# A change to a kernel

A Trainium2 kernel in Tile. Each change is traced through the code before it is run; then its result is given, and at the end why.

## The reference

~~~python
import numpy as np
def setup_inputs():
    batch, n_heads, seq_t, seq_s, channels = 8, 12, 512, 512, 64
    return {
        "x": np.random.randn(batch, n_heads, seq_t, channels).astype(np.float32),
        "y": np.random.randn(batch, n_heads, seq_s, channels).astype(np.float32),
    }
def reference(x: np.ndarray, y: np.ndarray) -> np.ndarray:
    return np.einsum('bhtc,bhsc->bhts', x, y).astype(np.float32)
import numpy as _np_drawn
_drawn = setup_inputs
def setup_inputs():
    _np_drawn.random.seed(105514959)
    return _drawn()
~~~

## The kernel

This version passes the check below.

~~~python
from contextlib import ExitStack
import concourse.bass as bass
import concourse.tile as tile
from concourse import bass_utils, mybir
from concourse._compat import with_exitstack
@with_exitstack
def kernel_body(
    ctx: ExitStack,
    tc: tile.TileContext,
    x: bass.AP,
    y: bass.AP,
    out: bass.AP,
):
    nc = tc.nc
    B, H, T, C = x.shape
    _, _, S, _ = y.shape
    P = 128
    G = 16
    Q = P // G
    R = T // Q
    NG = B * H // G
    NH = 2 * NG
    V = G // 4
    K = 8
    E = R // K
    D = 32
    SLOTS = 5
    fp32 = mybir.dt.float32
    bf16 = mybir.dt.bfloat16
    u32 = mybir.dt.uint32
    COPY = mybir.ActivationFunctionType.Copy
    assert C == 2 * D and S == T and R == 2 * D and Q * V == D
    xv = x.rearrange("b h t c -> (b h t c)").rearrange("(g p n) -> g p n", p=P, n=R * C)
    yv = y.rearrange("b h t c -> (b h t c)").rearrange("(g p n) -> g p n", p=P, n=R * C)
    ov = out.rearrange("b h t s -> (b h t s)").rearrange(
        "(o u h q n) -> o h q u n", u=2, h=V, q=Q * E, n=K * S
    )
    const = ctx.enter_context(tc.tile_pool(name="const", bufs=1))
    kept = ctx.enter_context(tc.tile_pool(name="kept", bufs=NG - 1))
    slots = ctx.enter_context(tc.tile_pool(name="slots", bufs=SLOTS))
    tpool = ctx.enter_context(tc.tile_pool(name="tpool", bufs=2))
    pmpool = ctx.enter_context(tc.tile_pool(name="pmpsum", bufs=2, space=bass.MemoryType.PSUM))
    loaded, inputs, mixed, made = {}, {}, {}, {}
    zeroed = [const.tile([P, K * E * D], u32, name=f"xb{half}") for half in range(2)]
    in_front = [nc.vector, nc.gpsimd, nc.vector, nc.scalar]
    def copy(engine, dst, src):
        if engine is nc.scalar:
            nc.scalar.activation(dst, src, COPY)
        else:
            engine.tensor_copy(dst, src)
    def slot():
        return slots.tile([P, K * S], fp32, name="slot")
    def load(n):
        loaded[n] = slot()
        nc.sync.dma_start(loaded[n], (yv if n % 2 else xv)[n // 2])
    def compress(n):
        src = loaded.pop(n)
        g = n // 2
        if n % 2 == 0:
            xk = kept.tile([P, R, C], bf16)
            nc.scalar.activation(xk.rearrange("p r c -> p (r c)"), src, COPY)
            inputs[g] = xk
            return
        ys = src.rearrange("p (r c) -> p r c", c=C)
        for half in range(2):
            yb = kept.tile([P, R // 2 * D], u32, name=f"yb{half}", bufs=NG - 1 + half)
            yv2 = yb.bitcast(bf16).rearrange("p (j c w) -> p j w c", j=R // 2, w=2)
            for ch in range(2):
                copy(
                    in_front[2 * half + ch],
                    yv2[ch * 64:(ch + 1) * 64],
                    ys[half * 64:(half + 1) * 64, :, ch * D:(ch + 1) * D].rearrange(
                        "p (j w) c -> p j w c", w=2
                    ),
                )
            mixed[2 * g + half] = yb
    def mix(i, engine, part):
        g, half = divmod(i, 2)
        ch, u = divmod(part, 2)
        lo = half * 64 + u * D
        xv2 = zeroed[half].bitcast(bf16).rearrange("p (k e c u) -> p k e c u", k=K, e=E, u=2)
        copy(
            engine,
            xv2[part * D:(part + 1) * D, :, :, :, u],
            inputs[g][lo:lo + D, :, ch * D:(ch + 1) * D].rearrange("p (e k) c -> p k e c", k=K),
        )
    def transposes(i):
        xb, yb = zeroed[i % 2], mixed.pop(i)
        xT = tpool.tile([P, K * D * E], u32)
        nc.vector.transpose(
            xT.rearrange("p (k r e) -> p k e r", k=K, e=E),
            xb.rearrange("p (k e c) -> p k e c", k=K, e=E),
        )
        yT = tpool.tile([P, D * R // 2], u32)
        nc.vector.transpose(
            yT.rearrange("p (r j) -> p j r", r=D), yb.rearrange("p (j c) -> p j c", c=D)
        )
        made[i] = (xT.bitcast(bf16).rearrange("p (k h m) -> p k h m", k=K, h=V), yT.bitcast(bf16))
    def result(o, otf):
        i, h = divmod(o, V)
        xT, yT = made[i]
        ot = otf.rearrange("p (r s) -> p r s", s=S)
        for k in range(0, K, 4):
            pm = pmpool.tile([P, 4, S], fp32)
            for j in range(4):
                nc.tensor.matmul(
                    pm[:, j, :], xT[:, k + j, h, :], yT[:, h * S:(h + 1) * S], start=True, stop=True
                )
            copy(nc.scalar, ot[:, k:k + 4, :], pm)
        nc.sync.dma_start(ov[i, h], otf)
    def prepare(i):
        if i < NH:
            transposes(i)
        if i + 1 < NH:
            for part in range(4):
                mix(i + 1, nc.vector, part)
    with tc.manual_schedule():
        for g in range(SLOTS):
            load(g)
        for half, engine, part in ((0, nc.vector, 256), (1, nc.gpsimd, 128)):
            for k in range(0, K * E * D, part):
                engine.memset(zeroed[half][:, k:k + part], 0.0)
        front = []
        for n in range(2 * NG):
            if n == 11:
                result(3, slot())
            compress(n)
            mix(n // 4, nc.gpsimd, n % 4)
            if n == 4:
                transposes(0)
            if n < 5:
                load(n + SLOTS)
            elif n in (6, 8):
                load(n // 2 + 7)
            elif n < 10:
                front.append(slot())
            if n > 7 and n < 11:
                result(n - 8, front[n - 8])
            if n == 9:
                transposes(1)
        prepare(2)
        for o in range(V, V * NH):
            result(o, slot())
            if o % V == V - 1:
                prepare(o // V + 2)
_INS = ['x', 'y']
_OUTS = [((8, 12, 512, 512), 'float32')]
def kernel(**inputs):
    import numpy as _np
    import concourse.bacc as _bacc
    import concourse.tile as _tile
    from concourse import mybir as _mybir
    from concourse.bass_utils import run_bass_kernel_spmd as _run
    nc = _bacc.Bacc("TRN2", target_bir_lowering=False, num_devices=1)
    arrays, args = {}, []
    for name in _INS:
        a = _np.ascontiguousarray(inputs[name])
        if a.dtype.kind in "iu":
            a = a.astype(_np.int64)
        arrays[f"in_{name}_dram"] = a
        args.append(nc.dram_tensor(f"in_{name}_dram", a.shape, _mybir.dt.from_np(a.dtype), kind="ExternalInput").ap())
    for i, (shape, dtype) in enumerate(_OUTS):
        dt = _mybir.dt.from_np(_np.dtype(dtype))
        args.append(nc.dram_tensor(f"out_{i}_dram", shape, dt, kind="ExternalOutput").ap())
    with _tile.TileContext(nc) as tc:
        kernel_body(tc, *args)
    r = _run(nc, [arrays], core_ids=[0])
    got = tuple(r.results[0][f"out_{i}_dram"] for i in range(len(_OUTS)))
    return got[0]
~~~

## The check

Each version is built for the chip and then run in the instruction-level simulator with its race detector on. The run must end, and the outputs must be finite and agree with the reference within bounds. A version can fail by a data race, a semaphore race, a deadlock, NaN or inf, wrong values, a read of memory that it has not written, or a refusal by the build. The simulator fills memory that was never written with NaN and refuses most reads of bytes that still belong to an earlier tile. Tile gives a tile its slot at its first write; tiles of one tag take their slots in the order in which the code first writes them, while other ready work may be reordered; a deadlock over slots is found when the kernel is built.

## Change 1, to the kernel above

~~~diff
--- before.py
+++ after.py
@@ -35,36 +35,81 @@
     ov = out.rearrange("b h t s -> (b h t s)").rearrange(
         "(o u h q n) -> o h q u n", u=2, h=V, q=Q * E, n=K * S
     )
-    const = ctx.enter_context(tc.tile_pool(name="const", bufs=1))
-    kept = ctx.enter_context(tc.tile_pool(name="kept", bufs=NG - 1))
-    slots = ctx.enter_context(tc.tile_pool(name="slots", bufs=SLOTS))
-    tpool = ctx.enter_context(tc.tile_pool(name="tpool", bufs=2))
-    pmpool = ctx.enter_context(tc.tile_pool(name="pmpsum", bufs=2, space=bass.MemoryType.PSUM))
-    loaded, inputs, mixed, made = {}, {}, {}, {}
-    zeroed = [const.tile([P, K * E * D], u32, name=f"xb{half}") for half in range(2)]
-    in_front = [nc.vector, nc.gpsimd, nc.vector, nc.scalar]
-    def copy(engine, dst, src):
-        if engine is nc.scalar:
-            nc.scalar.activation(dst, src, COPY)
-        else:
-            engine.tensor_copy(dst, src)
+    sb = ctx.enter_context(tc.tile_pool(name="sb", bufs=1))
+    ps = ctx.enter_context(tc.tile_pool(name="ps", bufs=1, space=bass.MemoryType.PSUM))
+    slots = [sb.tile([P, K * S], fp32, name=f"slot{i}") for i in range(SLOTS)]
+    xks = [sb.tile([P, R, C], bf16, name=f"xk{i}") for i in range(NG - 1)]
+    ybs = [[sb.tile([P, R // 2 * D], u32, name=f"yb{h}{i}") for i in range(NG - 1 + h)] for h in range(2)]
+    xbs = [sb.tile([P, K * E * D], u32, name=f"xb{half}") for half in range(2)]
+    xTs = [sb.tile([P, K * D * E], u32, name=f"xT{i}") for i in range(2)]
+    yTs = [sb.tile([P, D * R // 2], u32, name=f"yT{i}") for i in range(2)]
+    pms = [ps.tile([P, 4, S], fp32, name=f"pm{i}") for i in range(2)]
+    engines = {"act": nc.scalar, "dve": nc.vector, "pool": nc.gpsimd, "pe": nc.tensor, "sp": nc.sync}
+    sems, ticks, known, snaps, writer, readers = {}, {}, {e: {} for e in engines}, {}, {}, {}
+    def need(name, points):
+        best = {}
+        for p, v in points:
+            if known[name].get(p, 0) < v:
+                best[p] = max(best.get(p, 0), v)
+        for p, v in list(best.items()):
+            if any(snaps[q, w].get(p, 0) >= v for q, w in best.items() if q != p):
+                del best[p]
+        for p, v in best.items():
+            engines[name].wait_ge(sems[p], v)
+            known[name][p] = v
+            for q, w in snaps[p, v].items():
+                known[name][q] = max(known[name].get(q, 0), w)
+    def emit(name, make, reads=(), writes=(), dma=None):
+        points = [writer[r] for r in (*reads, *writes) if r in writer]
+        points += [v for w in writes for v in readers.get(w, ())]
+        need(name, [v for v in points if dma is not None or v[0] != name])
+        p, step = (name, 1) if dma is None else (f"dma{dma}", 16)
+        if p not in sems:
+            sems[p] = tc.alloc_semaphore(p)
+        make().then_inc(sems[p], step)
+        at = (p, ticks.get(p, 0) + step)
+        ticks[p] = at[1]
+        snaps[at] = {**known[name], p: at[1]}
+        if dma is None:
+            snaps[at][name] = at[1]
+        for r in reads:
+            readers.setdefault(r, []).append(at)
+        for w in writes:
+            writer[w], readers[w] = at, []
+    made_slots, loaded, later = [], {}, []
+    in_front = ["dve", "pool", "dve", "act"]
+    def copy(name, dst, src, reads, writes):
+        emit(
+            name,
+            lambda: nc.scalar.activation(dst, src, COPY)
+            if name == "act"
+            else engines[name].tensor_copy(dst, src),
+            reads,
+            writes,
+        )
     def slot():
-        return slots.tile([P, K * S], fp32, name="slot")
+        made_slots.append(len(made_slots) % SLOTS)
+        return made_slots[-1]
     def load(n):
-        loaded[n] = slot()
-        nc.sync.dma_start(loaded[n], (yv if n % 2 else xv)[n // 2])
+        i = loaded[n] = slot()
+        emit(
+            "sp",
+            lambda: nc.sync.dma_start(slots[i], (yv if n % 2 else xv)[n // 2]),
+            writes=[("slot", i)],
+            dma=i,
+        )
     def compress(n):
-        src = loaded.pop(n)
+        i = loaded.pop(n)
         g = n // 2
         if n % 2 == 0:
-            xk = kept.tile([P, R, C], bf16)
-            nc.scalar.activation(xk.rearrange("p r c -> p (r c)"), src, COPY)
-            inputs[g] = xk
+            xk = g % (NG - 1)
+            dst = xks[xk].rearrange("p r c -> p (r c)")
+            copy("act", dst, slots[i], [("slot", i)], [("xk", xk)])
             return
-        ys = src.rearrange("p (r c) -> p r c", c=C)
+        ys = slots[i].rearrange("p (r c) -> p r c", c=C)
         for half in range(2):
-            yb = kept.tile([P, R // 2 * D], u32, name=f"yb{half}", bufs=NG - 1 + half)
-            yv2 = yb.bitcast(bf16).rearrange("p (j c w) -> p j w c", j=R // 2, w=2)
+            b = g % (NG - 1 + half)
+            yv2 = ybs[half][b].bitcast(bf16).rearrange("p (j c w) -> p j w c", j=R // 2, w=2)
             for ch in range(2):
                 copy(
                     in_front[2 * half + ch],
@@ -72,60 +117,97 @@
                     ys[half * 64:(half + 1) * 64, :, ch * D:(ch + 1) * D].rearrange(
                         "p (j w) c -> p j w c", w=2
                     ),
+                    [("slot", i)],
+                    [("yb", half, b, ch)],
                 )
-            mixed[2 * g + half] = yb
-    def mix(i, engine, part):
+    def mix(i, name, part):
         g, half = divmod(i, 2)
         ch, u = divmod(part, 2)
         lo = half * 64 + u * D
-        xv2 = zeroed[half].bitcast(bf16).rearrange("p (k e c u) -> p k e c u", k=K, e=E, u=2)
+        xk = g % (NG - 1)
+        xv2 = xbs[half].bitcast(bf16).rearrange("p (k e c u) -> p k e c u", k=K, e=E, u=2)
         copy(
-            engine,
+            name,
             xv2[part * D:(part + 1) * D, :, :, :, u],
-            inputs[g][lo:lo + D, :, ch * D:(ch + 1) * D].rearrange("p (e k) c -> p k e c", k=K),
+            xks[xk][lo:lo + D, :, ch * D:(ch + 1) * D].rearrange("p (e k) c -> p k e c", k=K),
+            [("xk", xk)],
+            [("xb", half, part)],
         )
     def transposes(i):
-        xb, yb = zeroed[i % 2], mixed.pop(i)
-        xT = tpool.tile([P, K * D * E], u32)
-        nc.vector.transpose(
-            xT.rearrange("p (k r e) -> p k e r", k=K, e=E),
-            xb.rearrange("p (k e c) -> p k e c", k=K, e=E),
-        )
-        yT = tpool.tile([P, D * R // 2], u32)
-        nc.vector.transpose(
-            yT.rearrange("p (r j) -> p j r", r=D), yb.rearrange("p (j c) -> p j c", c=D)
-        )
-        made[i] = (xT.bitcast(bf16).rearrange("p (k h m) -> p k h m", k=K, h=V), yT.bitcast(bf16))
-    def result(o, otf):
+        g, half = divmod(i, 2)
+        b = g % (NG - 1 + half)
+        emit(
+            "dve",
+            lambda: nc.vector.transpose(
+                xTs[half].rearrange("p (k r e) -> p k e r", k=K, e=E),
+                xbs[half].rearrange("p (k e c) -> p k e c", k=K, e=E),
+            ),
+            [("xb", half, part) for part in range(4)],
+            [("xT", half)],
+        )
+        emit(
+            "dve",
+            lambda: nc.vector.transpose(
+                yTs[half].rearrange("p (r j) -> p j r", r=D),
+                ybs[half][b].rearrange("p (j c) -> p j c", c=D),
+            ),
+            [("yb", half, b, ch) for ch in range(2)],
+            [("yT", half)],
+        )
+    def products(o, k):
         i, h = divmod(o, V)
-        xT, yT = made[i]
-        ot = otf.rearrange("p (r s) -> p r s", s=S)
+        xT = xTs[i % 2].bitcast(bf16).rearrange("p (k h m) -> p k h m", k=K, h=V)
+        yT = yTs[i % 2].bitcast(bf16)
+        for j in range(4):
+            last = nc.tensor.matmul(
+                pms[k // 4][:, j, :], xT[:, k + j, h, :], yT[:, h * S:(h + 1) * S],
+                start=True, stop=True,
+            )
+        return last
+    def store(o, s):
+        i, h = divmod(o, V)
+        name = "act" if o % 4 == 3 else "sp"
+        emit(
+            name,
+            lambda: engines[name].dma_start(ov[i, h], slots[s]),
+            reads=[("slot", s)],
+            dma=s,
+        )
+    def result(o, s):
+        ot = slots[s].rearrange("p (r s) -> p r s", s=S)
         for k in range(0, K, 4):
-            pm = pmpool.tile([P, 4, S], fp32)
-            for j in range(4):
-                nc.tensor.matmul(
-                    pm[:, j, :], xT[:, k + j, h, :], yT[:, h * S:(h + 1) * S], start=True, stop=True
-                )
-            copy(nc.scalar, ot[:, k:k + 4, :], pm)
-        nc.sync.dma_start(ov[i, h], otf)
+            pm = k // 4
+            half = o // V % 2
+            emit("pe", lambda: products(o, k), [("xT", half), ("yT", half)], [("pm", pm)])
+            copy("act", ot[:, k:k + 4, :], pms[pm], [("pm", pm)], [("slot", s)])
+            if k == 0:
+                while later:
+                    store(*later.pop())
+        if o % 4 == 3:
+            later.append((o, s))
+        else:
+            store(o, s)
     def prepare(i):
         if i < NH:
             transposes(i)
         if i + 1 < NH:
             for part in range(4):
-                mix(i + 1, nc.vector, part)
-    with tc.manual_schedule():
+                mix(i + 1, "dve", part)
+    with tc.tile_critical():
         for g in range(SLOTS):
             load(g)
-        for half, engine, part in ((0, nc.vector, 256), (1, nc.gpsimd, 128)):
-            for k in range(0, K * E * D, part):
-                engine.memset(zeroed[half][:, k:k + part], 0.0)
+        for half, name in enumerate(("dve", "pool")):
+            emit(
+                name,
+                lambda: engines[name].memset(xbs[half], 0.0),
+                writes=[("xb", half, part) for part in range(4)],
+            )
         front = []
         for n in range(2 * NG):
             if n == 11:
                 result(3, slot())
             compress(n)
-            mix(n // 4, nc.gpsimd, n % 4)
+            mix(n // 4, "pool", n % 4)
             if n == 4:
                 transposes(0)
             if n < 5:
@@ -143,6 +225,9 @@
             result(o, slot())
             if o % V == V - 1:
                 prepare(o // V + 2)
+        store(*later.pop())
+        for i, name in enumerate(("sp", "pool", "dve", "pe", "act")):
+            need(name, [(f"dma{i}", ticks[f"dma{i}"])])
 _INS = ['x', 'y']
 _OUTS = [((8, 12, 512, 512), 'float32')]
 def kernel(**inputs):
~~~

### Trace

1. Hunks in order.
- Pools become fixed tiles, one tag each: `slots` ×5, `xks` ×5, `ybs` 5+6, `xbs`, `xTs`, `yTs`, `pms` ×2 (4 banks each).
- `need` and `emit` add manual semaphores: one per compute engine (step 1), one per slot `dma0..dma4` (step 16). `need` drops points with `v[0] == name` for non-DMA instructions.
- `slot` returns a round-robin index; `load`, `compress`, `mix`, `transposes` declare read and write keys.
- `products` issues four matmuls; `store` uses "act" when `o % 4 == 3` and is deferred through `later`.
- `manual_schedule` becomes `tile_critical`; one memset per `xbs` half; five final waits.

2. Constants. P=128, G=16, Q=8, R=64, NG=6, NH=12, V=4, K=8, E=8, D=32. Space per partition: slots 5×16 KiB = 80, xks 5×8 = 40, ybs 11×4 = 44, xbs 16, xTs 16, yTs 8; total 204 KiB = 208,896 bytes. The usable size is about 208 KiB = 212,992 bytes. The old pools gave the same tiles: 81,920 + 40,960 + 45,056 + 16,384 + 16,384 + 8,192 = 208,896. It fits. PSUM holds 2×4 = 8 banks.

3. Slot sequence. Loads 0..4 take slots 0..4; at n=0..4 loads 5..9 take slots 0..4, each after `compress(n)` read it. n=5: front[0]=slot 0 (load 5 just compressed). n=6: load 10 into slot 1. n=7: front[1]=slot 2. n=8: load 11 into slot 3, `result(0, 0)`. n=9: front[2]=slot 4, `result(1, 2)`. n=10: `result(2, 4)`. n=11: `result(3, 0)`. Does any write hit an unread load? Every slot is handed out after its compress was traced, and `readers` supplies the wait for a writer on another engine. o=4 takes slot 1, whose load 10 was compressed at n=10. The values are placed correctly.

4. Deferred store. `result(3, 0)` appends (3,0); o=4 (slot 1) flushes it after its k=0 copy, long before slot 0 is reused at o=8. The last, o=47, goes out through `store(*later.pop())`. Since `dma` is set, the filter keeps the same-engine point, so ACT waits on its own tick before its `dma_start`. The key ("slot", s) keeps only the k=4 copy as writer; the Trainium skill (PSUM page) gives the ScalarE queue as strict FIFO, and the tick value of the k=4 copy counts the k=0 copy too. No store reads early.

5. DMA semaphores. Can two DMAs on one slot be in flight together? A load waits for the slot's writer and readers. A store waits for the ACT copy, which waited for the earlier DMA of that slot, either as writer or as reader. The chain is serial, so each multiple of 16 means one finished DMA. For slot 0, SP issues load 5 after waiting on the ACT tick of compress 0, which followed `dma0 >= 16`; SP and ACT issuing on one semaphore stay ordered the same way. The final five waits cover each last store.

6. PE. `then_inc` sits on the last of four matmuls; matmuls complete in order. `pms[0]` is rewritten only after the ACT reader's tick, and ACT reads only after the PE tick, so no bank is shared at one time. Each `pms[..][:, j, :]` is one bank with `start=True`. `transposes(i+2)` overwrites `xT`/`yT` after the PE readers of i, traced before `prepare`. Closed.

7. Kept buffers. `xks[0]` is rewritten at n=10 (g=5). Its readers are mix(0) at n=0..3 and mix(1) at n=4..7 on pool, both traced earlier and waited for. `ybs[0][0]` is rewritten at n=11; its reader `transposes(0)` was at n=4. ch=1 on pool waits for DVE; ch=0 on DVE gets no wait, a same-engine write after read far apart. mix(2) at n=8..11 overwrites `xbs[0]` after `transposes(0)`, with a wait on DVE.

8. The same-engine filter. `need(name, [v for v in points if dma is not None or v[0] != name])` removes every DVE→DVE, ACT→ACT and pool→pool wait that Tile used to place. Does a same-engine read after write occur? At n=4, `transposes(0)` on DVE reads `ybs[0][0]` ch=0, written by DVE at n=1, and the zero lanes of `xbs[0]` from the DVE memset. Transitive cover: pool mix(0, part 0) waits on the DVE memset tick (dve=1), so the memset is covered through the pool wait. The DVE yb write at n=1 is dve tick 2. Pool's known DVE value through mix(0,3) is still 1: pool's yb copy writes a different key (ch=1), and ACT's ticks at that time carry no DVE value. Nothing makes DVE wait for dve ≥ 2 before the yT transpose reads those bytes; other DVE instructions lie between (n=1 half 1, two at n=3, the xT transpose).

9. A tighter case. `prepare(2)` runs `transposes(2)`, then four DVE `mix(3, "dve", part)` writing `xbs[1]`. The next DVE instruction, in `prepare(3)` after o=7, is the transpose reading `xbs[1]`. Its waits: `xT[1]` readers on PE (o=4..7); the writer points are DVE's own and are dropped. Does the PE snapshot cover the mix ticks? PE for o=4..7 waited on DVE only up to `transposes(1)`, which is earlier than mix(3). ACT and SP never wait on those ticks. So mix(3, part 3) and the transpose are consecutive on DVE, read after write, with no semaphore relating them. The Trainium skill (VectorE page) states that the drain does not make a same-engine read after write safe: a following copy saw the writer's last columns stale, and a semaphore or an intervening op removes it. Here no op intervenes; only the elapsed time of the PE wait does. The same pattern repeats at every `prepare(i)` up to i=11.

10. Pool neighbours. The pool memset of `xbs[1]` and mix(1) at n=4..7 write the same bytes with no pool wait. The memset is ordered only indirectly: no wait chain returns its tick to pool, since `known["pool"]` never records its own value. The Trainium skill (GPSIMD page) warns that consecutive Pool instructions are no barrier between cores. This is a second unordered pair, write after write. ACT writing a slot it read earlier (slot 1 at o=4, read at n=10) is a third, milder one.

11. Deadlock and build. Every wait names a tick traced earlier, and each engine's stream follows trace order, so no cycle forms. Ten semaphores at most are allocated ("sp" has only DMA ones: nine). PE ticks reach 96, ACT about 108. Pool never touches PSUM, and DMAs cast nothing. The code of `tc.alloc_semaphore` and `tile_critical` is not printed.

12. Weighing. Cross-engine and DMA ordering close in steps 3 to 7, and values would agree. The faults are the unsynchronised same-engine pairs, present on every schedule: first the DVE yb write against the yT transpose at n=4 and the pool memset against mix(1), then the adjacent mix→transpose pair of step 9. The Trainium skill does not say how the race detector treats program order on one engine; the VectorE page's hardware rule makes the adjacent mix→transpose pair of step 9 unordered. The forecast is a reported data race on SBUF.

Verdict before the run: it fails with a data race (chance of passing: 30 in 100).

### Result

The version failed with a data race.

~~~text
RaceCondition: Serialization hazard (Pool instruction with Q7 core 4 writing SBUF partitions 64-79 then Pool instruction with Q7 core 0 writing SBUF partitions 64-79): the earlier instruction is Pool instruction #5 and engine Pool is only synchronized with Pool instructions through #4 when the current instruction issues; two Q7 cores both reading, or both writing, the same 16 SBUF partitions at the same time can corrupt data and hang the Pool engine (seen on trn2 hardware). Make the Pool engine wait for the earlier instruction's completion before it issues the current one.
Earlier instruction:
I-98 :  PL Memset out=[dt.uint32@xb1_83_set:[[2048, 128], [1, 2048]]] mode=Const constant=0  update:S[pool]++1
Current instruction:
I-109 :  PL TensorCopy wait:S[dma1]>=16 out=[dt.bfloat16@yb00_71_set+131072:[[2048, 64], [64, 32], [1, 2], [2, 32]]] in=[dt.float32@slot1_62_set+32:[[4096, 64], [64, 64], [1, 32]]]  update:S[pool]++1
~~~

## Trying a fix

The message pairs the Pool memset of `xb1`, instruction #5 over 128 partitions, with the Pool copy of `compress(1)` into `yb00`. That copy starts at offset 131072 = 64 × 2048, so partition 64. Cores are counted from an operand's start: core 4 of the memset and core 0 of the copy both write partitions 64-79. The bytes differ, so no key in `emit` links them; the copy waits only for `dma1`. The filter `v[0] != name` would drop a Pool point anyway. Step 10 suspected Pool neighbours, but another pair. A repair must make each Pool instruction wait for its predecessor, whatever the keys. `emit` is the one place through which all pass. The same filter drops true DVE and ACT dependencies, such as step 9's mix before transpose, so it goes too.

~~~diff
--- before.py
+++ after.py
@@ -63,5 +63,7 @@
         points = [writer[r] for r in (*reads, *writes) if r in writer]
         points += [v for w in writes for v in readers.get(w, ())]
-        need(name, [v for v in points if dma is not None or v[0] != name])
+        if name == "pool" and name in ticks:
+            points.append((name, ticks[name]))
+        need(name, points)
         p, step = (name, 1) if dma is None else (f"dma{dma}", 16)
         if p not in sems:
~~~

Each Pool instruction now waits, directly or through another engine's snapshot, until the preceding Pool tick has arrived, so no two overlap across cores. Recorded DVE and ACT dependencies gain waits as well. Every added point has an earlier tick and an entry in `snaps`, so no cycle or missing key arises, and no space or semaphore is added. The remaining risk is a semaphore or completion fault that the early stop hid, or a detector that refuses a transitive Pool wait. Chance of passing: 83 in 100.

The patched version passed the check.

The run confirms that the reported race is gone and that nothing it hid fails the check; the patched version was not run on a chip. The patch cures the fault with some surplus order: Pool mixes on disjoint partitions, and ACT's two copies into one slot, lose any overlap. "A repair must make each Pool instruction wait" is too strong: for this pair, a wait on the memset suffices. Dropping the filter is not tested alone.

## Why change 1 failed

Two Q7 cores must not both read, or both write, the same 16 partitions at once, even in different tiles; the rule and its chip harm, corruption and hangs on trn2, rest on the message. The Trainium skill's GPSIMD Engine Reference adds that consecutive Pool instructions are no barrier between cores. In the original kernel Tile placed the semaphores, which likely ordered these instructions; those waits are not printed.

The trace in hindsight. The outcome came by neighbouring causes; the reported pair was never named. Steps 8 to 10 decided it.

Step 1, "`need` drops points": the filter stands in the call that `emit` makes; `need` itself never compares a point's engine with `name`.

Step 10, "never records its own value": false. Load 6 waits on pool tick 3, load 7's snapshot carries it, and Pool's `dma2>=32` wait at n=7 imports it, ordering mix(1) part 3 after the memset. Parts 0 to 2 stay without that wait.

Step 10, "a third, milder one": ordered. PE at o=4 waits on ACT's o=3 copy, which follows `compress(10)`, and ACT waits on PE.

Step 12, "first the DVE yb write … at n=4": the memset and the Pool copy at n=1 come earlier.

Step 12's doubt on same-engine order is settled for Pool only. The patched version orders the VectorE pairs too, but no run tests them alone.

To carry over. When Tile's semaphores are replaced by waits tracked per buffer, list the GpSimd instructions in order with input and output partitions. The cores are counted from each operand's start partition, so two instructions can both read, or both write, the same 16 partitions with different cores. The later one must then be ordered after the earlier one's completion, directly or through another engine, even when the tiles differ.
